# A change to a kernel

A Trainium2 kernel in Tile. Each change is traced through the code before it is run; then its result is given, and at the end why.

## The reference

~~~python
import math
import jax, jax.numpy as jnp
from jax import lax
import numpy as np
D_MODEL = 2048
BATCH = 1
SEQ = 512
DEPTH = 1
MIX_WIDTH = D_MODEL
ATTN_WIDTH = MIX_WIDTH // 2
CONV_WIDTH = MIX_WIDTH - ATTN_WIDTH
N_HEADS = 8
HEAD_DIM = ATTN_WIDTH // N_HEADS
QK_DIM = HEAD_DIM // 2
CONV_K = 3
D_FF = ((8 * D_MODEL + 3 * 256 - 1) // (3 * 256)) * 256
N_BUCKETS = 32
MAX_DISTANCE = 128
Q_BLOCK = 128
NORM_EPS = 1e-6
SUBLN_EPS = 1e-5
IN_COLS = 3 * ATTN_WIDTH + 3 * CONV_WIDTH
kernel_name = "hybrid_diffattn_shortconv_sandwich"
def rms_norm(x, g, eps=NORM_EPS):
    xf = x.astype(jnp.float32)
    y = xf * lax.rsqrt(jnp.mean(xf * xf, axis=-1, keepdims=True) + eps)
    return (y * g.astype(jnp.float32)).astype(x.dtype)
def rel_bucket(dist):
    n = jnp.maximum(dist, 0)
    max_exact = N_BUCKETS // 2
    nf = jnp.maximum(n, max_exact).astype(jnp.float32)
    large = max_exact + (jnp.log(nf / max_exact) / math.log(MAX_DISTANCE / max_exact)
                         * (N_BUCKETS - max_exact)).astype(jnp.int32)
    large = jnp.minimum(large, N_BUCKETS - 1)
    return jnp.where(n < max_exact, n, large)
def diff_attention(q, k, v, lam, rel_bias):
    b, s = q.shape[0], q.shape[1]
    nb = s // Q_BLOCK
    scale = QK_DIM ** -0.5
    k_pos = jnp.arange(s, dtype=jnp.int32)
    q_blocks = q.reshape(b, nb, Q_BLOCK, N_HEADS, 2, QK_DIM).transpose(1, 0, 2, 3, 4, 5)
    starts = jnp.arange(nb, dtype=jnp.int32) * Q_BLOCK
    def block(args):
        q_blk, start = args
        q_pos = start + jnp.arange(Q_BLOCK, dtype=jnp.int32)
        dist = q_pos[:, None] - k_pos[None, :]
        bias = jnp.transpose(rel_bias[rel_bucket(dist)], (2, 0, 1)).astype(jnp.float32)
        logits = jnp.einsum('bqhcd,bkhcd->bhcqk', q_blk, k).astype(jnp.float32) * scale
        logits = logits + bias[None, :, None]
        logits = jnp.where(dist >= 0, logits, -jnp.inf)
        p = jax.nn.softmax(logits, axis=-1)
        w = (p[:, :, 0] - lam * p[:, :, 1]).astype(v.dtype)
        return jnp.einsum('bhqk,bkhe->bqhe', w, v)
    o = lax.map(block, (q_blocks, starts))
    return o.transpose(1, 0, 2, 3, 4).reshape(b, s, N_HEADS, HEAD_DIM)
def short_conv(h, w):
    return lax.conv_general_dilated(
        h, w[:, None, :].astype(h.dtype), window_strides=(1,),
        padding=[(CONV_K - 1, 0)], dimension_numbers=('NWC', 'WIO', 'NWC'),
        feature_group_count=h.shape[-1])
def setup_inputs(seed: int = 0) -> dict:
    key = jax.random.key(seed)
    ks = jax.random.split(key, 20)
    f32 = jnp.float32
    nrm = lambda k, shape, s: jax.random.normal(k, shape, f32) * s
    gain = lambda k, shape: 1.0 + 0.05 * jax.random.normal(k, shape, f32)
    return {
        "x": jax.random.normal(ks[0], (BATCH, SEQ, D_MODEL), f32),
        "w_in": nrm(ks[1], (DEPTH, D_MODEL, IN_COLS), D_MODEL ** -0.5),
        "w_out": nrm(ks[2], (DEPTH, MIX_WIDTH, D_MODEL), MIX_WIDTH ** -0.5),
        "lambda_q1": nrm(ks[3], (DEPTH, QK_DIM), 0.1),
        "lambda_k1": nrm(ks[4], (DEPTH, QK_DIM), 0.1),
        "lambda_q2": nrm(ks[5], (DEPTH, QK_DIM), 0.1),
        "lambda_k2": nrm(ks[6], (DEPTH, QK_DIM), 0.1),
        "subln_gain": gain(ks[7], (DEPTH, HEAD_DIM)),
        "conv_w": nrm(ks[8], (DEPTH, CONV_K, CONV_WIDTH), CONV_K ** -0.5),
        "conv_norm_gain": gain(ks[9], (DEPTH, CONV_WIDTH)),
        "rel_bias": nrm(ks[10], (N_BUCKETS, N_HEADS), 0.5),
        "w_gate": nrm(ks[11], (DEPTH, D_MODEL, D_FF), D_MODEL ** -0.5),
        "w_up": nrm(ks[12], (DEPTH, D_MODEL, D_FF), D_MODEL ** -0.5),
        "w_down": nrm(ks[13], (DEPTH, D_FF, D_MODEL), D_FF ** -0.5),
        "norm_mix_pre": gain(ks[14], (DEPTH, D_MODEL)),
        "norm_mix_post": gain(ks[15], (DEPTH, D_MODEL)),
        "norm_ffn_pre": gain(ks[16], (DEPTH, D_MODEL)),
        "norm_ffn_post": gain(ks[17], (DEPTH, D_MODEL)),
    }
def reference(x, w_in, w_out, lambda_q1, lambda_k1, lambda_q2, lambda_k2, subln_gain,
              conv_w, conv_norm_gain, rel_bias, w_gate, w_up, w_down,
              norm_mix_pre, norm_mix_post, norm_ffn_pre, norm_ffn_post):
    b, s, _ = x.shape
    A, C = ATTN_WIDTH, CONV_WIDTH
    split_at = [A, 2 * A, 3 * A, 3 * A + C, 3 * A + 2 * C]
    for l in range(DEPTH):
        lambda_init = 0.8 - 0.6 * math.exp(-0.3 * l)
        hn = rms_norm(x, norm_mix_pre[l])
        proj = hn @ w_in[l]
        q, k, v, gate_b, gate_c, hc = jnp.split(proj, split_at, axis=-1)
        q = q.reshape(b, s, N_HEADS, 2, QK_DIM)
        k = k.reshape(b, s, N_HEADS, 2, QK_DIM)
        v = v.reshape(b, s, N_HEADS, HEAD_DIM)
        lam = (jnp.exp(jnp.sum(lambda_q1[l].astype(jnp.float32) * lambda_k1[l].astype(jnp.float32)))
               - jnp.exp(jnp.sum(lambda_q2[l].astype(jnp.float32) * lambda_k2[l].astype(jnp.float32)))
               + lambda_init)
        a = diff_attention(q, k, v, lam, rel_bias)
        a = rms_norm(a, subln_gain[l], SUBLN_EPS) * (1.0 - lambda_init)
        a = a.reshape(b, s, A)
        c = gate_b * short_conv(gate_c * hc, conv_w[l])
        c = rms_norm(c, conv_norm_gain[l])
        mix = jnp.concatenate([a, c], axis=-1) @ w_out[l]
        x = x + rms_norm(mix, norm_mix_post[l])
        hn = rms_norm(x, norm_ffn_pre[l])
        f = (jax.nn.silu(hn @ w_gate[l]) * (hn @ w_up[l])) @ w_down[l]
        x = x + rms_norm(f, norm_ffn_post[l])
    return x
_drawn_inputs = setup_inputs
def setup_inputs(seed=0):
    import zlib
    import numpy as np
    out = dict(_drawn_inputs(seed))
    spreads = {}
    factors = {'lambda_q1': 3.938, 'lambda_k1': 2.858, 'lambda_q2': 8.0}
    for name, (base, spread) in spreads.items():
        noise = np.random.default_rng([zlib.crc32(name.encode()), seed]).standard_normal(out[name].shape)
        drawn = base * np.exp(spread * noise) if base else spread * noise
        out[name] = __import__('jax').numpy.asarray(drawn.astype(out[name].dtype))
    for name, factor in factors.items():
        out[name] = (out[name] * factor).astype(out[name].dtype)
    return out
~~~

## The kernel

This version passes the check below. Lines that stand in the diff are not repeated here, as marked.

~~~python
# ... lines 1 to 4 stand in the diff
import concourse.tile as tile
from concourse import mybir
from concourse._compat import with_exitstack
from concourse.masks import make_identity
F32 = mybir.dt.float32
F32R = mybir.dt.float32r
AF = mybir.ActivationFunctionType
ALU = mybir.AluOpType
PSUM = bass.MemoryType.PSUM
DRAM = bass.MemoryType.DRAM
P = 128
D = 2048
S = 512
NT = S // P
KC = D // P
A = 1024
NH = 8
HD = 128
QK = 64
FF = 5632
G = 4
NB = 32
MAX_DISTANCE = 128
VL = 640
EPS = 1e-6
SUB_EPS = 1e-5
LAMBDA_INIT = 0.8 - 0.6 * math.exp(-0.3 * 0)
SCALE = QK**-0.5
MASKED = -3.0e38
def bucket_rows():
    dist = S - 1 - np.arange(VL)
    n = np.maximum(dist, 0)
    exact = NB // 2
    nf = np.maximum(n, exact).astype(np.float32)
    large = exact + (np.log(nf / exact) / math.log(MAX_DISTANCE / exact) * (NB - exact)).astype(np.int32)
    b = np.where(n < exact, n, np.minimum(large, NB - 1))
    rows = np.zeros((NB, VL), np.float32)
    live = dist >= 0
    rows[b[live], np.arange(VL)[live]] = 1.0 / SCALE
    return rows
@with_exitstack
def trunk(ctx: ExitStack, tc: tile.TileContext, a, out):
    nc = tc.nc
    w_in, w_out, w_gate, w_up, w_down = (a[n][0] for n in ("w_in", "w_out", "w_gate", "w_up", "w_down"))
    x = a["x"][0]
    out = out[0]
    const = ctx.enter_context(tc.tile_pool(name="const", bufs=1))
    small = ctx.enter_context(tc.tile_pool(name="small", bufs=4))
    wp = ctx.enter_context(tc.tile_pool(name="wp", bufs=2))
    dram = ctx.enter_context(tc.tile_pool(name="dram", bufs=1, space=DRAM))
    ps = ctx.enter_context(tc.tile_pool(name="ps", bufs=4, space=PSUM))
    def mm_bank(name):
        return ps.tile([P, 512], F32, tag="mm", name=name)
    def aux_bank(name):
        return ps.tile([P, 512], F32, tag="aux", name=name)
    act_hi = const.tile([P, NT, KC, P], F32R, name="act_hi")
    act_lo = const.tile([P, NT, KC, P], F32R, name="act_lo")
    ident = const.tile([P, P], F32, name="ident")
    make_identity(nc, ident)
    ones = const.tile([P, P], F32, name="ones")
    nc.gpsimd.memset(ones, 1.0)
    mhalf = const.tile([P, 4], F32, name="mhalf")
    nc.gpsimd.memset(mhalf, -0.5)
    def split(hi, lo, src):
        nc.scalar.copy(hi, src)
        nc.vector.tensor_tensor(out=lo, in0=src, in1=hi.bitcast(F32), op=ALU.subtract)
    def rsqrt_mean(ss, n, width, eps, name):
        v = small.tile([P, n], F32, tag=f"v{n}", name=f"v_{name}")
        nc.vector.tensor_scalar(out=v, in0=ss, scalar1=1.0 / width, scalar2=eps, op0=ALU.mult, op1=ALU.add)
        r = small.tile([P, n], F32, tag=f"r{n}", name=f"r_{name}")
        nc.gpsimd.tensor_tensor(out=r, in0=v, in1=mhalf[:, :n], op=ALU.pow)
        return r
    def gain_rows(pool, name):
# ... lines 78 to 117 stand in the diff
        for t in range(NT):
            xt = sp.tile([P, D], F32, tag="x", bufs=NT, name=f"x_{t}")
            nc.sync.dma_start(xt, x[t * P : (t + 1) * P, :])
            xts.append(xt)
            if t == 0:
                gB = gain_rows(sp, "norm_mix_pre")
        oh = sp.tile([NB, VL], F32, tag="oh", name="oh")
        nc.sync.dma_start(oh, a["bucket_rows"])
        rb = sp.tile([NB, NH], F32, tag="rb", name="rb")
        nc.sync.dma_start(rb, a["rel_bias"])
        vec = sp.tile([NH, VL], F32, tag="vec", name="vec")
        for i in range(2):
            b = aux_bank(f"pvec_{i}")
            nc.tensor.matmul(b[:NH, : VL // 2], lhsT=rb, rhs=oh[:, i * (VL // 2) : (i + 1) * (VL // 2)], start=True, stop=True)
            nc.vector.tensor_copy(vec[:, i * (VL // 2) : (i + 1) * (VL // 2)], b[:NH, : VL // 2])
        d1 = dram.tile([NH, VL], F32, name="d1")
# ... lines 134 to 144 stand in the diff
    lamd = const.tile([P, 2], F32, name="lamd")
    lamj = const.tile([P, 2, QK], F32, name="lamj")
    for i in range(2):
        nc.vector.tensor_tensor_reduce(
            out=lamj[:, i, :], in0=lamv[:, 2 * i, :], in1=lamv[:, 2 * i + 1, :], scale=1.0, scalar=0.0,
            op0=ALU.mult, op1=ALU.add, accum_out=lamd[:, i : i + 1],
        )
    lame = const.tile([P, 2], F32, name="lame")
    nc.scalar.activation(lame, lamd, AF.Exp)
    nlam = const.tile([P, 1], F32, name="nlam")
    nc.vector.tensor_sub(nlam, lame[:, 1:2], lame[:, 0:1])
    nc.vector.tensor_scalar_add(nlam, nlam, -LAMBDA_INIT)
    gsub = const.tile([P, 1], F32, name="gsub")
    nc.sync.dma_start(gsub, a["subln_gain"].rearrange("o e -> e o"))
    nc.vector.tensor_scalar_mul(gsub, gsub, 1.0 - LAMBDA_INIT)
    gcv = const.tile([P, 8], F32, name="gcv")
    cw = const.tile([P, 3, 8], F32, name="cw")
    with nc.allow_non_contiguous_dma(reason="a few small vectors"):
        nc.sync.dma_start(gcv, a["conv_norm_gain"][0].rearrange("(j p) -> p j", p=P))
        for i in range(3):
            nc.sync.dma_start(cw[:, i, :], a["conv_w"][0, i].rearrange("(j p) -> p j", p=P))
    at = ctx.enter_context(ExitStack())
    ap_ = at.enter_context(tc.tile_pool(name="attn", bufs=1))
    aT = ap_.tile([P, NH, S], F32, name="aT")
# ... lines 169 to 176 stand in the diff
                for k in range(4):
                    kc = 4 * q4 + k
# ... lines 179 to 190 stand in the diff
                    for k in range(8):
                        kc = 8 * half + k
                        cs = slice(j * P, (j + 1) * P)
# ... lines 194 to 202 stand in the diff
            h = 2 * hp + j
            hi = ap_.tile([P, S], F32R, tag=f"{which}hi", bufs=2, name=f"{which}hi_{h}")
            lo = ap_.tile([P, S], F32R, tag=f"{which}lo", bufs=2, name=f"{which}lo_{h}")
# ... lines 206 to 271 stand in the diff
        nc.scalar.activation(aT[:, h, :], pt, AF.Copy, scale=gsub)
    held = {}
    def done_h(j, b):
        t = ap_.tile([P, S], F32, tag="hs", bufs=2, name=f"hs_{j}")
        nc.scalar.copy(t, b)
        held[j] = t
    def done_c(jj):
        def done(j, b):
            u = ap_.tile([P, S + 2], F32, tag="u", bufs=1, name=f"u_{jj}_{j}")
            nc.gpsimd.memset(u[:, 0:2], 0.0)
            nc.vector.tensor_mul(u[:, 2:], b, held.pop(j))
            y = ap_.tile([P, S], F32, tag="y", bufs=2, name=f"y_{jj}_{j}")
            n = 2 * jj + j
            nc.vector.tensor_scalar_mul(y, u[:, 2 : S + 2], cw[:, 2, n : n + 1])
            for i in (1, 0):
                nc.vector.scalar_tensor_tensor(
                    out=y, in0=u[:, i : S + i], scalar=cw[:, i, n : n + 1], in1=y, op0=ALU.mult, op1=ALU.add
                )
            held["y", j] = y
        return done
    def done_b(jj):
        def done(j, b):
            n = 2 * jj + j
            y = held.pop(("y", j))
            nc.vector.tensor_mul(y, b, y)
            if n == 0:
                nc.scalar.activation(sqacc, y, AF.Square)
            else:
                sq = ap_.tile([P, S], F32, tag="hs", bufs=2, name=f"sq_{n}")
                nc.scalar.activation(sq, y, AF.Square)
# ... lines 302 to 447 stand in the diff
    "conv_norm_gain", "rel_bias", "w_gate", "w_up", "w_down", "norm_mix_pre", "norm_mix_post",
    "norm_ffn_pre", "norm_ffn_post",
]
def kernel(**inputs):
    import concourse.bacc as bacc
    from concourse.bass_utils import run_bass_kernel_spmd
    nc = bacc.Bacc("TRN2", target_bir_lowering=False, num_devices=1, dynamic_dma_scratch_size=1024)
    arrays = {f"in_{n}": np.ascontiguousarray(inputs[n]) for n in _INS}
    arrays["in_bucket_rows"] = bucket_rows()
    args = {
        n[3:]: nc.dram_tensor(n, v.shape, mybir.dt.from_np(v.dtype), kind="ExternalInput").ap()
        for n, v in arrays.items()
    }
    out = nc.dram_tensor("out", (1, S, D), F32, kind="ExternalOutput").ap()
    with tile.TileContext(nc) as tc:
        trunk(tc, args, out)
    r = run_bass_kernel_spmd(nc, [arrays], core_ids=[0])
    return r.results[0]["out"]
~~~

## The check

Each version is built for the chip and then run in the instruction-level simulator with its race detector on. The run must end, and the outputs must be finite and agree with the reference within bounds. A version can fail by a data race, a semaphore race, a deadlock, NaN or inf, wrong values, a read of memory that it has not written, or a refusal by the build. The simulator fills memory that was never written with NaN and refuses most reads of bytes that still belong to an earlier tile. Tile gives a tile its slot at its first write; tiles of one tag take their slots in the order in which the code first writes them, while other ready work may be reordered; a deadlock over slots is found when the kernel is built.

## Change 1, to the kernel above

~~~diff
--- before.py
+++ after.py
@@ -1,4 +1,5 @@
 import math
+from collections import deque
 from contextlib import ExitStack
 import numpy as np
 import concourse.bass as bass
@@ -78,40 +79,61 @@
         t = pool.tile([P, D], F32, tag="gain", name=f"g_{name}")
         nc.sync.dma_start(t, a[name][0:1, :].broadcast_to([P, D]))
         return t
-    def load_chunk(src, n, m, name):
+    def load_chunk(src, n, m, name, parts=None):
         raw = wp.tile([P, n, m], F32, tag="raw", name=f"raw_{name}")
         nc.sync.dma_start(raw, src.rearrange("(n p) m -> p n m", p=P))
-        hi = wp.tile([P, n, m], F32R, tag="hi", name=f"hi_{name}")
-        lo = wp.tile([P, n, m], F32R, tag="lo", name=f"lo_{name}")
+        if parts is None:
+            hi = wp.tile([P, n, m], F32R, tag="hi", name=f"hi_{name}")
+            lo = wp.tile([P, n, m], F32R, tag="lo", name=f"lo_{name}")
+        else:
+            hi, lo = parts(name)
         split(hi, lo, raw)
         return hi, lo
     def mm3(o, lhi, llo, rhi, rlo, start, stop):
         nc.tensor.matmul(o, lhsT=lhi, rhs=rhi, start=start, stop=False)
         nc.tensor.matmul(o, lhsT=lhi, rhs=rlo, start=False, stop=False)
         nc.tensor.matmul(o, lhsT=llo, rhs=rhi, start=False, stop=stop)
-    def norm_to_act(xn, t, xt, ss, gB, name):
-        r = rsqrt_mean(ss, 1, D, EPS, name)
-        nc.vector.scalar_tensor_tensor(out=xn, in0=xt, scalar=r, in1=gB, op0=ALU.mult, op1=ALU.mult)
-        for k4 in range(KC // 4):
-            b = aux_bank(f"pt_{name}_{k4}")
-            for i in range(4):
-                k = 4 * k4 + i
-                nc.tensor.transpose(b[:, i * P : (i + 1) * P], xn[:, k * P : (k + 1) * P], ident)
-            sl = slice(4 * k4, 4 * k4 + 4)
-            split(
-                act_hi[:, t, sl, :].rearrange("p k n -> p (k n)"),
-                act_lo[:, t, sl, :].rearrange("p k n -> p (k n)"),
-                b,
-            )
+    def to_act(t, xn, k4, name):
+        b = aux_bank(f"pt_{name}_{k4}")
+        for i in range(4):
+            k = 4 * k4 + i
+            nc.tensor.transpose(b[:, i * P : (i + 1) * P], xn[:, k * P : (k + 1) * P], ident)
+        sl = slice(4 * k4, 4 * k4 + 4)
+        split(
+            act_hi[:, t, sl, :].rearrange("p k n -> p (k n)"),
+            act_lo[:, t, sl, :].rearrange("p k n -> p (k n)"),
+            b,
+        )
+    def scale_rows(xn, xt, r, gB, k4):
+        cs = slice(k4 * 512, (k4 + 1) * 512)
+        nc.vector.scalar_tensor_tensor(
+            out=xn[:, cs], in0=xt[:, cs], scalar=r, in1=gB[:, cs], op0=ALU.mult, op1=ALU.mult
+        )
     jobs = []
-    def run_jobs(ahead=1):
-        loaded = {}
-        for i in range(len(jobs)):
-            for j in range(i, min(i + ahead + 1, len(jobs))):
-                if j not in loaded:
-                    loaded[j] = load_chunk(*jobs[j][0])
-            jobs[i][1](*loaded.pop(i))
-        jobs.clear()
+    side = deque()
+    def add_job(specs, go, ahead=1):
+        jobs.append((specs, go, ahead))
+    def side_step():
+        while side:
+            try:
+                next(side[0])
+                return
+            except StopIteration:
+                side.popleft()
+    def run_jobs():
+        specs = [(i, s) for i, (ss, _, _) in enumerate(jobs) for s in ss]
+        loaded = {i: [] for i in range(len(jobs))}
+        at = due = 0
+        for i, (ss, go, ahead) in enumerate(jobs):
+            due += len(ss)
+            while at < min(due + ahead, len(specs)):
+                j, sp_ = specs[at]
+                loaded[j].append(load_chunk(*sp_))
+                at += 1
+            for _ in go(loaded.pop(i)):
+                side_step()
+        while side:
+            side_step()
     start = tc.tile_pool(name="start", bufs=1)
     with start as sp:
         xts = []
@@ -134,11 +156,35 @@
         nc.sync.dma_start(d1, vec)
         d2 = dram.tile([P, NH, VL], F32, name="d2")
         nc.sync.dma_start(d2, bass.AP(d1.tensor, d1.offset, [[0, P], [VL, NH], [1, VL]]))
-        for t in range(NT):
-            junk = sp.tile([P, D], F32, tag="junk", bufs=2, name=f"junk_{t}")
+        def part(n):
+            def parts(name):
+                return (
+                    sp.tile([P, 4, 512], F32R, tag=f"hi{n}", name=f"hi_{name}"),
+                    sp.tile([P, 4, 512], F32R, tag=f"lo{n}", name=f"lo_{name}"),
+                )
+            return parts
+        def v_spec(cg, q4):
+            c0 = 2 * A + cg * 512
+            return w_in[q4 * 512 : (q4 + 1) * 512, c0 : c0 + 512], 4, 512, f"v{cg}_{q4}"
+        vb = [mm_bank(f"pv_0_{t}") for t in range(NT)]
+        vch = []
+        def v_part(t, q4):
+            for k in range(4):
+                kc = 4 * q4 + k
+                mm3(vb[t], act_hi[:, t, kc, :], act_lo[:, t, kc, :], vch[q4][0][:, k, :], vch[q4][1][:, k, :], kc == 0, kc == KC - 1)
+        for t in range(NT):
+            xn = sp.tile([P, D], F32, tag="xn", bufs=2, name=f"xn_{t}")
             ss = small.tile([P, 1], F32, tag="ss1", name=f"ss_{t}")
-            nc.scalar.activation(junk, xts[t], AF.Square, accum_out=ss)
-            norm_to_act(junk, t, xts[t], ss, gB, f"pre{t}")
+            nc.scalar.activation(xn, xts[t], AF.Square, accum_out=ss)
+            r = rsqrt_mean(ss, 1, D, EPS, f"pre{t}")
+            for k4 in range(4):
+                scale_rows(xn, xts[t], r, gB, k4)
+                to_act(t, xn, k4, f"pre{t}")
+            vch.append(load_chunk(*v_spec(0, t), part(t) if t < 2 else None))
+            for q4 in range(t):
+                v_part(t, q4)
+            for t2 in range(t + 1):
+                v_part(t2, t)
     lamv = const.tile([P, 4, QK], F32, name="lamv")
     for i, n in enumerate(("lambda_q1", "lambda_k1", "lambda_q2", "lambda_k2")):
         nc.sync.dma_start(lamv[:, i, :], a[n][0:1, :].broadcast_to([P, QK]))
@@ -169,8 +215,11 @@
     cT = ap_.tile([P, 8, S], F32, name="cT")
     v_sb = ap_.tile([P, NT, A], F32, name="v_sb")
     sqacc = ap_.tile([P, S], F32, name="sqacc")
+    for t in range(NT):
+        nc.scalar.copy(v_sb[:, t, :512], vb[t])
     def job_v(cg, q4, banks):
-        def go(hi, lo):
+        def go(ch):
+            (hi, lo), = ch
             for t in range(NT):
                 if q4 == 0:
                     banks.append(mm_bank(f"pv_{cg}_{t}"))
@@ -179,12 +228,15 @@
                     mm3(banks[t], act_hi[:, t, kc, :], act_lo[:, t, kc, :], hi[:, k, :], lo[:, k, :], kc == 0, kc == KC - 1)
                 if q4 == 3:
                     nc.scalar.copy(v_sb[:, t, cg * 512 : (cg + 1) * 512], banks[t])
-        c0 = 2 * A + cg * 512
-        jobs.append(((w_in[q4 * 512 : (q4 + 1) * 512, c0 : c0 + 512], 4, 512, f"v{cg}_{q4}"), go))
-    def job_cols(w, c0, name, done):
+                yield
+        add_job([v_spec(cg, q4)], go)
+    def col_spec(w, c0, half, name):
+        return w[half * 1024 : (half + 1) * 1024, c0 : c0 + 256], 8, 256, f"{name}_{half}"
+    def job_cols(w, c0, name, done, after=None):
         banks = []
         def part(half):
-            def go(hi, lo):
+            def go(ch):
+                (hi, lo), = ch
                 for j in range(2):
                     if half == 0:
                         banks.append(mm_bank(f"pc_{name}_{j}"))
@@ -194,9 +246,30 @@
                         mm3(banks[j], hi[:, k, cs], lo[:, k, cs], act_hi[:, :, kc, :], act_lo[:, :, kc, :], kc == 0, kc == KC - 1)
                     if half == 1:
                         done(j, banks[j])
+                    yield
+                if half == 1 and after is not None:
+                    side.append(after())
             return go
         for half in range(2):
-            jobs.append(((w[half * 1024 : (half + 1) * 1024, c0 : c0 + 256], 8, 256, f"{name}_{half}"), part(half)))
+            add_job([col_spec(w, c0, half, name)], part(half))
+    def job_cols_late(w, c0, name, done):
+        def go(ch):
+            banks = [mm_bank(f"pc_{name}_{j}") for j in range(2)]
+            for n, ts in enumerate((slice(0, NT - 1), slice(NT - 1, NT))):
+                cols = slice(ts.start * P, ts.stop * P)
+                for half, (hi, lo) in enumerate(ch):
+                    for j in range(2):
+                        for k in range(8):
+                            kc = 8 * half + k
+                            cs = slice(j * P, (j + 1) * P)
+                            mm3(
+                                banks[j][:, cols], hi[:, k, cs], lo[:, k, cs], act_hi[:, ts, kc, :], act_lo[:, ts, kc, :],
+                                kc == 0, kc == KC - 1,
+                            )
+                        if n == 1 and half == 1:
+                            done(j, banks[j])
+                        yield
+        add_job([col_spec(w, c0, half, name) for half in range(2)], go)
     qk = {}
     def done_qk(which, hp):
         def done(j, b):
@@ -206,66 +279,93 @@
             split(hi, lo, b)
             qk[which, h] = (hi, lo)
         return done
-    def attention(h):
-        (qhi, qlo), (khi, klo) = qk.pop(("q", h)), qk.pop(("k", h))
-        bt = ap_.tile([P, S], F32, tag="bt", bufs=2, name=f"bt_{h}")
-        nc.sync.dma_start(bt, bass.AP(d2.tensor, d2.offset + h * VL + P - 1, [[NH * VL - 1, P], [1, S]]))
-        nc.gpsimd.affine_select(
-            out=bt[:, S - P :], in_=bt[:, S - P :], pattern=[[-1, P]], compare_op=ALU.is_ge, fill=MASKED,
-            base=0, channel_multiplier=1,
+    def heads(hs):
+        at_ = [(h, qt) for h in hs for qt in range(NT)]
+        st = {}
+        for i in range(len(at_) + 3):
+            if i < len(at_):
+                scores(*at_[i], st)
+            if 1 <= i <= len(at_):
+                weights(*at_[i - 1], st)
+            if 2 <= i <= len(at_) + 1:
+                values(*at_[i - 2], st)
+            if 3 <= i and at_[i - 3][1] == NT - 1:
+                head_out(at_[i - 3][0], st)
+            yield
+    def scores(h, qt, st):
+        if qt == 0:
+            bt = ap_.tile([P, S], F32, tag="bt", bufs=2, name=f"bt_{h}")
+            nc.sync.dma_start(bt, bass.AP(d2.tensor, d2.offset + h * VL + P - 1, [[NH * VL - 1, P], [1, S]]))
+            nc.gpsimd.affine_select(
+                out=bt[:, S - P :], in_=bt[:, S - P :], pattern=[[-1, P]], compare_op=ALU.is_ge, fill=MASKED,
+                base=0, channel_multiplier=1,
+            )
+            vhi = ap_.tile([P, NT, HD], F32R, tag="vhi", bufs=2, name=f"vhi_{h}")
+            vlo = ap_.tile([P, NT, HD], F32R, tag="vlo", bufs=2, name=f"vlo_{h}")
+            split(vhi, vlo, v_sb[:, :, h * HD : (h + 1) * HD])
+            st["bt", h], st["v", h] = bt, (vhi, vlo)
+        (qhi, qlo), (khi, klo), bt = qk["q", h], qk["k", h], st["bt", h]
+        n = (qt + 1) * P
+        qs = slice(qt * P, n)
+        pss = [aux_bank(f"pss_{h}_{qt}_{c}") for c in range(2)]
+        ops = [(qhi, khi), (qhi, klo), (qlo, khi)]
+        for i, (l, r) in enumerate(ops):
+            for c in range(2):
+                cs = slice(c * QK, (c + 1) * QK)
+                nc.tensor.matmul(pss[c][:, :n], lhsT=l[cs, qs], rhs=r[cs, :n], start=i == 0, stop=i == 2)
+        e = ap_.tile([P, 2, S], F32, tag="e", bufs=2, name=f"e_{h}_{qt}")
+        mx = small.tile([P, 2], F32, tag="mx", name=f"mx_{h}_{qt}")
+        sm = small.tile([P, 2], F32, tag="sm", name=f"sm_{h}_{qt}")
+        for c in range(2):
+            nc.vector.tensor_tensor_reduce(
+                out=e[:, c, :n], in0=pss[c][:, :n], in1=bt[:, S - n :], scale=1.0, scalar=MASKED,
+                op0=ALU.add, op1=ALU.max, accum_out=mx[:, c : c + 1],
+            )
+        nc.vector.tensor_scalar_mul(mx, mx, -SCALE)
+        for c in range(2):
+            nc.scalar.activation(
+                e[:, c, :n], e[:, c, :n], AF.Exp, bias=mx[:, c : c + 1], scale=SCALE, accum_out=sm[:, c : c + 1]
+            )
+        rs = small.tile([P, 2], F32, tag="rs", name=f"rs_{h}_{qt}")
+        nc.vector.reciprocal(rs, sm)
+        nc.vector.tensor_mul(rs[:, 1:2], rs[:, 1:2], nlam)
+        nc.vector.tensor_scalar_mul(e[:, 1, :n], e[:, 1, :n], rs[:, 1:2])
+        nc.vector.scalar_tensor_tensor(
+            out=e[:, 0, :n], in0=e[:, 0, :n], scalar=rs[:, 0:1], in1=e[:, 1, :n], op0=ALU.mult, op1=ALU.add
         )
-        vhi = ap_.tile([P, NT, HD], F32R, tag="vhi", bufs=2, name=f"vhi_{h}")
-        vlo = ap_.tile([P, NT, HD], F32R, tag="vlo", bufs=2, name=f"vlo_{h}")
-        split(vhi, vlo, v_sb[:, :, h * HD : (h + 1) * HD])
-        pa = aux_bank(f"pa_{h}")
+        st["e", h, qt] = e
+    def weights(h, qt, st):
+        n = (qt + 1) * P
+        e = st.pop(("e", h, qt))
+        pt = aux_bank(f"ptw_{h}_{qt}")
+        for kt in range(qt + 1):
+            ks = slice(kt * P, (kt + 1) * P)
+            nc.tensor.transpose(pt[:, ks], e[:, 0, ks], ident)
+        whi = ap_.tile([P, S], F32R, tag="whi", bufs=2, name=f"whi_{h}_{qt}")
+        wlo = ap_.tile([P, S], F32R, tag="wlo", bufs=2, name=f"wlo_{h}_{qt}")
+        split(whi[:, :n], wlo[:, :n], pt[:, :n])
+        st["w", h, qt] = whi, wlo
+    def values(h, qt, st):
+        if qt == 0:
+            st["pa", h] = aux_bank(f"pa_{h}")
+        pa, (vhi, vlo), (whi, wlo) = st["pa", h], st["v", h], st.pop(("w", h, qt))
+        qs = slice(qt * P, (qt + 1) * P)
+        for kt in range(qt + 1):
+            ks = slice(kt * P, (kt + 1) * P)
+            mm3(pa[:, qs], whi[:, ks], wlo[:, ks], vhi[:, kt, :], vlo[:, kt, :], kt == 0, kt == qt)
+        if qt < NT - 1:
+            return
+        an = ap_.tile([P, NT, HD], F32, tag="an", name=f"an_{h}")
         ssa = small.tile([P, NT], F32, tag="ssa", name=f"ssa_{h}")
-        for qt in range(NT):
-            n = (qt + 1) * P
-            qs = slice(qt * P, n)
-            pss = [aux_bank(f"pss_{h}_{qt}_{c}") for c in range(2)]
-            ops = [(qhi, khi), (qhi, klo), (qlo, khi)]
-            for i, (l, r) in enumerate(ops):
-                for c in range(2):
-                    cs = slice(c * QK, (c + 1) * QK)
-                    nc.tensor.matmul(pss[c][:, :n], lhsT=l[cs, qs], rhs=r[cs, :n], start=i == 0, stop=i == 2)
-            e = ap_.tile([P, 2, S], F32, tag="e", bufs=2, name=f"e_{h}_{qt}")
-            mx = small.tile([P, 2], F32, tag="mx", name=f"mx_{h}_{qt}")
-            sm = small.tile([P, 2], F32, tag="sm", name=f"sm_{h}_{qt}")
-            for c in range(2):
-                nc.vector.tensor_tensor_reduce(
-                    out=e[:, c, :n], in0=pss[c][:, :n], in1=bt[:, S - n :], scale=1.0, scalar=MASKED,
-                    op0=ALU.add, op1=ALU.max, accum_out=mx[:, c : c + 1],
-                )
-            nc.vector.tensor_scalar_mul(mx, mx, -SCALE)
-            for c in range(2):
-                nc.scalar.activation(
-                    e[:, c, :n], e[:, c, :n], AF.Exp, bias=mx[:, c : c + 1], scale=SCALE, accum_out=sm[:, c : c + 1]
-                )
-            rs = small.tile([P, 2], F32, tag="rs", name=f"rs_{h}_{qt}")
-            nc.vector.reciprocal(rs, sm)
-            nc.vector.tensor_mul(rs[:, 1:2], rs[:, 1:2], nlam)
-            nc.vector.tensor_scalar_mul(e[:, 1, :n], e[:, 1, :n], rs[:, 1:2])
-            nc.vector.scalar_tensor_tensor(
-                out=e[:, 0, :n], in0=e[:, 0, :n], scalar=rs[:, 0:1], in1=e[:, 1, :n], op0=ALU.mult, op1=ALU.add
-            )
-            pt = aux_bank(f"ptw_{h}_{qt}")
-            for kt in range(qt + 1):
-                ks = slice(kt * P, (kt + 1) * P)
-                nc.tensor.transpose(pt[:, ks], e[:, 0, ks], ident)
-            whi = ap_.tile([P, S], F32R, tag="whi", bufs=2, name=f"whi_{h}_{qt}")
-            wlo = ap_.tile([P, S], F32R, tag="wlo", bufs=2, name=f"wlo_{h}_{qt}")
-            split(whi[:, :n], wlo[:, :n], pt[:, :n])
-            for kt in range(qt + 1):
-                ks = slice(kt * P, (kt + 1) * P)
-                mm3(pa[:, qs], whi[:, ks], wlo[:, ks], vhi[:, kt, :], vlo[:, kt, :], kt == 0, kt == qt)
-        an = ap_.tile([P, NT, HD], F32, tag="an", name=f"an_{h}")
-        for qt in range(NT):
-            qs = slice(qt * P, (qt + 1) * P)
-            nc.scalar.activation(an[:, qt, :], pa[:, qs], AF.Square, accum_out=ssa[:, qt : qt + 1])
+        for t in range(NT):
+            nc.scalar.activation(an[:, t, :], pa[:, t * P : (t + 1) * P], AF.Square, accum_out=ssa[:, t : t + 1])
         r = rsqrt_mean(ssa, NT, HD, SUB_EPS, f"sub{h}")
         nc.vector.tensor_tensor(
             out=an, in0=pa.rearrange("p (t e) -> p t e", e=HD), in1=r[:, :, None].broadcast_to([P, NT, HD]), op=ALU.mult
         )
+        st["an", h] = an
+    def head_out(h, st):
+        an = st.pop(("an", h))
         pt = aux_bank(f"pta_{h}")
         for t in range(NT):
             nc.tensor.transpose(pt[:, t * P : (t + 1) * P], an[:, t, :], ident)
@@ -302,146 +402,189 @@
                 nc.vector.tensor_add(sqacc, sqacc, sq)
             nc.vector.tensor_scalar_mul(cT[:, n, :], y, gcv[:, n : n + 1])
         return done
-    for cg in range(2):
-        banks = []
-        for q4 in range(4):
-            job_v(cg, q4, banks)
+    banks = []
+    for q4 in range(4):
+        job_v(1, q4, banks)
     for p in range(4):
         job_cols(w_in, p * 256, f"q{p}", done_qk("q", p))
-        job_cols(w_in, A + p * 256, f"k{p}", done_qk("k", p))
+        job_cols(w_in, A + p * 256, f"k{p}", done_qk("k", p), after=lambda p=p: heads((2 * p, 2 * p + 1)))
         job_cols(w_in, 3 * A + 2 * A + p * 256, f"h{p}", done_h)
-        def then(spec, go, p=p):
-            def both(hi, lo):
-                go(hi, lo)
-                attention(2 * p)
-                attention(2 * p + 1)
-            return spec, both
-        i = len(jobs) - 2
         job_cols(w_in, 3 * A + A + p * 256, f"c{p}", done_c(p))
         job_cols(w_in, 3 * A + p * 256, f"b{p}", done_b(p))
-        jobs[i] = then(*jobs[i])
-    run_jobs()
-    p4 = aux_bank("p4")
-    for t in range(NT):
-        nc.tensor.matmul(p4[:, t : t + 1], lhsT=sqacc[:, t * P : (t + 1) * P], rhs=ones[:, 0:1], start=True, stop=True)
-    rc = rsqrt_mean(p4[:, :NT], NT, 1024, EPS, "conv")
-    dg = ap_.tile([P, NT, P], F32, tag="y", bufs=2, name="dg")
-    for t in range(NT):
-        nc.vector.tensor_scalar_mul(dg[:, t, :], ident, rc[:, t : t + 1])
-    prc = aux_bank("prc")
-    nc.tensor.matmul(prc, lhsT=ones, rhs=dg.rearrange("p t n -> p (t n)"), start=True, stop=True)
     def as_tokens(t):
         return t.rearrange("p (t n) -> p t n", n=P)
-    for k in range(8):
-        split(act_hi[:, :, k, :], act_lo[:, :, k, :], as_tokens(aT[:, k, :]))
-    for k in range(8):
-        nc.vector.tensor_mul(cT[:, k, :], prc, cT[:, k, :])
-        split(act_hi[:, :, 8 + k, :], act_lo[:, :, 8 + k, :], as_tokens(cT[:, k, :]))
-    at.close()
-    fp = ctx.enter_context(tc.tile_pool(name="ffn", bufs=1))
-    macc = fp.tile([P, NT, D], F32, name="macc")
+    def conv_norm():
+        p4 = aux_bank("p4")
+        for t in range(NT):
+            nc.tensor.matmul(p4[:, t : t + 1], lhsT=sqacc[:, t * P : (t + 1) * P], rhs=ones[:, 0:1], start=True, stop=True)
+        rc = rsqrt_mean(p4[:, :NT], NT, 1024, EPS, "conv")
+        dg = ap_.tile([P, NT, P], F32, tag="y", bufs=2, name="dg")
+        for t in range(NT):
+            nc.vector.tensor_scalar_mul(dg[:, t, :], ident, rc[:, t : t + 1])
+        yield
+        prc = aux_bank("prc")
+        nc.tensor.matmul(prc, lhsT=ones, rhs=dg.rearrange("p t n -> p (t n)"), start=True, stop=True)
+        for k in range(8):
+            nc.vector.tensor_mul(cT[:, k, :], prc, cT[:, k, :])
+            split(act_hi[:, :, 8 + k, :], act_lo[:, :, 8 + k, :], as_tokens(cT[:, k, :]))
+        at.close()
+        yield
+    def to_mix(_):
+        while side:
+            side_step()
+        for k in range(8):
+            split(act_hi[:, :, k, :], act_lo[:, :, k, :], as_tokens(aT[:, k, :]))
+        side.append(conv_norm())
+        return
+        yield
+    add_job([], to_mix)
+    late = {}
+    ss4 = [small.tile([P, 4], F32, tag="ss4", name=f"ss4_{t}") for t in range(NT)]
     x1d = dram.tile([NT, P, D], F32, name="x1d")
-    gpost = gain_rows(fp, "norm_mix_post")
-    gpre = fp.tile([P, D], F32, tag="gain2", name="gpre")
-    nc.sync.dma_start(gpre, a["norm_ffn_pre"][0:1, :].broadcast_to([P, D]))
-    ss4 = [small.tile([P, 4], F32, tag="ss4", name=f"ss4_{t}") for t in range(NT)]
+    def open_ffn(_):
+        fp = late["fp"] = ctx.enter_context(tc.tile_pool(name="ffn", bufs=1))
+        late["macc"] = fp.tile([P, NT, D], F32, name="macc")
+        late["post"] = gain_rows(fp, "norm_mix_post")
+        late["pre"] = fp.tile([P, D], F32, tag="gain2", name="gpre")
+        nc.sync.dma_start(late["pre"], a["norm_ffn_pre"][0:1, :].broadcast_to([P, D]))
+        return
+        yield
+    def h_parts(name):
+        return tuple(late["fp"].tile([P, G, S], F32R, tag=t, bufs=2, name=f"{t}_{name}") for t in ("hhi", "hlo"))
     def evac_mix(cg, t, b):
+        macc = late["macc"]
         cs = slice(cg * 512, (cg + 1) * 512)
         nc.scalar.activation(macc[:, t, cs], b, AF.Square, accum_out=ss4[t][:, cg : cg + 1])
-        nc.vector.tensor_mul(macc[:, t, cs], b, gpost[:, cs])
+        nc.vector.tensor_mul(macc[:, t, cs], b, late["post"][:, cs])
     def residual(t):
-        xt = fp.tile([P, D], F32, tag="xio", bufs=2, name=f"xr_{t}")
+        macc = late["macc"][:, t, :]
+        xt = late["fp"].tile([P, D], F32, tag="xio", bufs=2, name=f"xr_{t}")
         nc.sync.dma_start(xt, x[t * P : (t + 1) * P, :])
         ss = small.tile([P, 1], F32, tag="ss1", name=f"ssm_{t}")
         nc.vector.reduce_sum(ss, ss4[t], axis=mybir.AxisListType.X)
         r = rsqrt_mean(ss, 1, D, EPS, f"mix{t}")
-        nc.vector.scalar_tensor_tensor(out=xt, in0=macc[:, t, :], scalar=r, in1=xt, op0=ALU.mult, op1=ALU.add)
-        nc.scalar.dma_start(x1d[t], xt)
-        ss2 = small.tile([P, 1], F32, tag="ss1", name=f"ssx_{t}")
-        nc.scalar.activation(macc[:, t, :], xt, AF.Square, accum_out=ss2)
-        norm_to_act(macc[:, t, :], t, xt, ss2, gpre, f"ffn{t}")
+        sx = small.tile([P, 4], F32, tag="ss4b", name=f"ssx_{t}")
+        for c in range(4):
+            cs = slice(c * 512, (c + 1) * 512)
+            nc.vector.scalar_tensor_tensor(out=xt[:, cs], in0=macc[:, cs], scalar=r, in1=xt[:, cs], op0=ALU.mult, op1=ALU.add)
+            nc.scalar.activation(macc[:, cs], xt[:, cs], AF.Square, accum_out=sx[:, c : c + 1])
+        nc.sync.dma_start(x1d[t], xt)
+        ss2 = small.tile([P, 1], F32, tag="ss1", name=f"ssn_{t}")
+        nc.vector.reduce_sum(ss2, sx, axis=mybir.AxisListType.X)
+        r2 = rsqrt_mean(ss2, 1, D, EPS, f"ffn{t}")
+        yield
+        yield
+        for k4 in range(4):
+            scale_rows(macc, xt, r2, late["pre"], k4)
+        yield
+        for k4 in range(4):
+            to_act(t, macc, k4, f"ffn{t}")
+            if k4 % 2:
+                yield
+    def out_spec(cg, q4, parts=None):
+        return w_out[q4 * 512 : (q4 + 1) * 512, cg * 512 : (cg + 1) * 512], 4, 512, f"o{cg}_{q4}", parts
+    def out_part(b, t, q4, hi, lo, first, last_):
+        for k in range(4):
+            kc = 4 * q4 + k
+            mm3(b, act_hi[:, t, kc, :], act_lo[:, t, kc, :], hi[:, k, :], lo[:, k, :], first and k == 0, last_ and k == 3)
     def job_out(cg, q4, banks):
-        def go(hi, lo):
+        def go(ch):
             for t in range(NT):
                 if q4 == 0:
                     banks.append(mm_bank(f"po_{cg}_{t}"))
-                for k in range(4):
-                    kc = 4 * q4 + k
-                    mm3(banks[t], act_hi[:, t, kc, :], act_lo[:, t, kc, :], hi[:, k, :], lo[:, k, :], kc == 0, kc == KC - 1)
+                out_part(banks[t], t, q4, *ch[0], q4 == 0, q4 == 3)
                 if q4 == 3:
                     evac_mix(cg, t, banks[t])
-                    if cg == 3:
-                        residual(t)
-        jobs.append(((w_out[q4 * 512 : (q4 + 1) * 512, cg * 512 : (cg + 1) * 512], 4, 512, f"o{cg}_{q4}"), go))
-    for cg in range(4):
+                yield
+        add_job([out_spec(cg, q4)], go, ahead=2 if (cg, q4) == (2, 3) else 1)
+    def out_last(ch):
+        for t in range(NT):
+            b = mm_bank(f"po_3_{t}")
+            order = (0, 1, 2, 3) if t < NT - 1 else (0, 3, 1, 2)
+            for i, q4 in enumerate(order):
+                out_part(b, t, q4, *ch[q4], i == 0, i == 3)
+                if i == 3:
+                    evac_mix(3, t, b)
+                    side.append(residual(t))
+                yield
+    for cg in range(3):
         banks = []
         for q4 in range(4):
             job_out(cg, q4, banks)
+            if (cg, q4) == (0, 2):
+                add_job([], open_ffn)
+    add_job([out_spec(3, q4, h_parts if q4 in (1, 2) else None) for q4 in range(4)], out_last)
     NG = FF // (G * P)
     hts = {}
     fin = {}
     def done_gate(j, b):
-        s = fp.tile([P, S], F32, tag="sg", bufs=2, name=f"sg_{j}")
+        s = late["fp"].tile([P, S], F32, tag="sg", bufs=2, name=f"sg_{j}")
         nc.scalar.activation(s, b, AF.Silu)
         held["g", j] = s
     def done_up(g, pr):
         def done(j, b):
             if (g, "hi") not in hts:
-                hts[g, "hi"] = fp.tile([P, G, S], F32R, tag="hhi", bufs=2, name=f"hhi_{g}")
-                hts[g, "lo"] = fp.tile([P, G, S], F32R, tag="hlo", bufs=2, name=f"hlo_{g}")
+                hts[g, "hi"], hts[g, "lo"] = h_parts(f"h{g}")
             s = held.pop(("g", j))
             nc.vector.tensor_mul(s, b, s)
             split(hts[g, "hi"][:, 2 * pr + j, :], hts[g, "lo"][:, 2 * pr + j, :], s)
         return done
+    def down_spec(g, cg, parts=None):
+        return w_down[g * G * P : (g + 1) * G * P, cg * 512 : (cg + 1) * 512], G, 512, f"d{g}_{cg}", parts
+    def down_part(g, cg, t, hi, lo):
+        hhi, hlo = hts[g, "hi"], hts[g, "lo"]
+        b = aux_bank(f"pd_{g}_{cg}_{t}")
+        for k in range(G):
+            ts = slice(t * P, (t + 1) * P)
+            mm3(b, hhi[:, k, ts], hlo[:, k, ts], hi[:, k, :], lo[:, k, :], k == 0, k == G - 1)
+        m = late["macc"][:, t, cg * 512 : (cg + 1) * 512]
+        if g == 0:
+            nc.vector.tensor_copy(m, b)
+        else:
+            nc.vector.tensor_add(m, m, b)
     def job_down(g, cg):
-        cs = slice(cg * 512, (cg + 1) * 512)
-        def go(hi, lo):
-            hhi, hlo = hts[g, "hi"], hts[g, "lo"]
-            if g == NG - 1 and cg == 0:
-                fin["g"] = fp.tile([P, D], F32, tag="gain", name="gfin")
-                nc.sync.dma_start(fin["g"], a["norm_ffn_post"][0:1, :].broadcast_to([P, D]))
+        def go(ch):
             for t in range(NT):
-                b = aux_bank(f"pd_{g}_{cg}_{t}")
-                for k in range(G):
-                    ts = slice(t * P, (t + 1) * P)
-                    mm3(b, hhi[:, k, ts], hlo[:, k, ts], hi[:, k, :], lo[:, k, :], k == 0, k == G - 1)
-                m = macc[:, t, cs]
-                if g == 0:
-                    nc.vector.tensor_copy(m, b)
-                else:
-                    nc.vector.tensor_add(m, m, b)
-                if g == NG - 1:
-                    last(t, cg)
-        jobs.append(((w_down[g * G * P : (g + 1) * G * P, cs], G, 512, f"d{g}_{cg}"), go))
-    def last(t, cg):
-        cs = slice(cg * 512, (cg + 1) * 512)
-        if cg == 0:
-            fin["ss", t] = small.tile([P, 4], F32, tag="ss4", name=f"ssf_{t}")
-        j = fp.tile([P, S], F32, tag="sg", bufs=2, name=f"fj_{t}_{cg}")
-        nc.scalar.activation(j, macc[:, t, cs], AF.Square, accum_out=fin["ss", t][:, cg : cg + 1])
-        nc.gpsimd.tensor_mul(macc[:, t, cs], macc[:, t, cs], fin["g"][:, cs])
-        if cg == 3:
+                down_part(g, cg, t, *ch[0])
+                yield
+        add_job([down_spec(g, cg)], go)
+    def act_parts(_):
+        return tuple(x_[:, 0, :, :].rearrange("p (a b) n -> p a (b n)", b=4) for x_ in (act_hi, act_lo))
+    def down_last(ch):
+        fp, macc = late["fp"], late["macc"]
+        gfin = fp.tile([P, D], F32, tag="gain", name="gfin")
+        nc.sync.dma_start(gfin, a["norm_ffn_post"][0:1, :].broadcast_to([P, D]))
+        for t in range(NT):
             xt = fp.tile([P, D], F32, tag="xio", bufs=2, name=f"x1_{t}")
             nc.sync.dma_start(xt, x1d[t])
+            ssf = small.tile([P, 4], F32, tag="ss4", name=f"ssf_{t}")
+            for cg in range(4):
+                cs = slice(cg * 512, (cg + 1) * 512)
+                m = macc[:, t, cs]
+                down_part(NG - 1, cg, t, *ch[cg])
+                j = fp.tile([P, S], F32, tag="sg", bufs=2, name=f"fj_{t}_{cg}")
+                nc.scalar.activation(j, m, AF.Square, accum_out=ssf[:, cg : cg + 1])
+                nc.gpsimd.tensor_mul(m, m, gfin[:, cs])
+                yield
             ss = small.tile([P, 1], F32, tag="ss1", name=f"ssl_{t}")
-            nc.vector.reduce_sum(ss, fin["ss", t], axis=mybir.AxisListType.X)
+            nc.vector.reduce_sum(ss, ssf, axis=mybir.AxisListType.X)
             r = rsqrt_mean(ss, 1, D, EPS, f"fin{t}")
-            for c in range(2):
-                c2 = slice(c * 1024, (c + 1) * 1024)
+            for c in range(4):
+                cs = slice(c * 512, (c + 1) * 512)
                 nc.vector.scalar_tensor_tensor(
-                    out=xt[:, c2], in0=macc[:, t, c2], scalar=r, in1=xt[:, c2], op0=ALU.mult, op1=ALU.add
+                    out=xt[:, cs], in0=macc[:, t, cs], scalar=r, in1=xt[:, cs], op0=ALU.mult, op1=ALU.add
                 )
-                nc.sync.dma_start(out[t * P : (t + 1) * P, c2], xt[:, c2])
+                if c % 2:
+                    nc.sync.dma_start(out[t * P : (t + 1) * P, (c - 1) * 512 : (c + 1) * 512], xt[:, (c - 1) * 512 : (c + 1) * 512])
     for g in range(NG):
         for pr in range(2):
             c0 = g * G * P + pr * 256
-            job_cols(w_gate, c0, f"g{g}_{pr}", done_gate)
+            (job_cols_late if (g, pr) == (0, 0) else job_cols)(w_gate, c0, f"g{g}_{pr}", done_gate)
             job_cols(w_up, c0, f"u{g}_{pr}", done_up(g, pr))
             if pr == 0 and g > 0:
                 for cg in range(4):
                     job_down(g - 1, cg)
-    for cg in range(4):
-        job_down(NG - 1, cg)
+    add_job([down_spec(NG - 1, cg, (None, h_parts, act_parts, None)[cg]) for cg in range(4)], down_last)
     run_jobs()
 _INS = [
     "x", "w_in", "w_out", "lambda_q1", "lambda_k1", "lambda_q2", "lambda_k2", "subln_gain", "conv_w",
~~~

### Trace

1. The hunks in order.
- `load_chunk` gains `parts`, so hi/lo may go to other tags.
- `norm_to_act` splits into `scale_rows` and `to_act`.
- `run_jobs` takes generators, a lookahead per job and a `side` deque.
- The start phase adds `xn` (2 bufs), `hi0/lo0/hi1/lo1`, and V column group 0 in four `mm` banks.
- `job_v`, `job_cols` yield; `job_cols_late` takes two specs and splits tokens into 0..383 and 384..511.
- Attention becomes `heads`, a skewed pipeline over `aux`.
- `conv_norm`, `to_mix`, `open_ffn` turn into side work or jobs; `at.close()` moves into a generator.
- `residual` becomes a generator; `out_last` puts two chunks in `hhi/hlo`; `down_last` also borrows `hhi/hlo` and `act_hi/act_lo` at t=0.

2. Space. Start pool: x 32768, gain 8192, oh 2560, rb 32, vec 2560, xn 16384, four parts 32768: 95264 bytes. Const 68384, wp 49152 and small 11 tags × 4 × 32 = 1408 give 118944, total 214208. The attention phase is tighter: aT, cT, v_sb 49152; sqacc 2048; q/k 16384; bt 4096; vhi/vlo 8192; e 8192; whi/wlo 8192; an 2048; hs 4096; u 2080 padded; y 4096: 108576. With 118944 that is 227520. The partition has 229376, less the requested 1024 scratch and small reserves: about 228,200. It fits by about 700; the diff adds only `ss4b`, 128 bytes. The ffn pool is 102400, smaller.

3. V in the start phase. For t=0: `v_part(0,0)`. For t=2: `v_part(2,0)`, `v_part(2,1)`, then `v_part(0..2,2)`. For t=3: bank 3 gets q4 0,1,2,3 and the others get q4 3. Each bank starts at kc 0 and ends at kc 15, and `to_act(t, ...)` is traced before any read of row block t. Four `mm` banks are live, with `aux` for transposes. The copies to `v_sb[:, t, :512]` precede every `heads`. Clean.

4. Attention pipeline. Does a later q tile steal a slot still to be read? `heads` for a pair has 8+3 = 11 steps, appended after the last k yield. The h, c and b jobs give 12 yields, so all 11 are traced before the next `done_qk`. `e` and `w` have two buffers with a one-step skew. `pa_h` has its last read traced at i=5 and `pa_{h+1}` is first written at i=6. The `aux` peak is two scores, one transpose and one `pa`: four slots. For p=3, `to_mix` drains `side` first. No cycle appears.

5. Conv norm. After `to_mix`, job (0,0) reads only kc 0..3, from aT. Its first yield runs the statistics, its second writes kc 8..15 and closes the pool. Job (0,2) is the first reader of kc 8, traced later. `open_ffn` comes before (0,3), whose `evac_mix` is the first use of `late["macc"]`. These orders hold.

6. Slots around `out_last`. o3_0 and o3_3 take the wp slots, o3_1 and o3_2 both `hhi/hlo` slots. The lookahead chunk g0_0_0 must wait for o3_0, whose last reader is in `out_last` and needs no later hi/lo tile; other ready work can pass. The first h tile comes after. No deadlock is found.

7. Does every `to_act(t, ...)` of the FFN norm come before the reads in `job_cols_late`? Dependencies follow traced order, so this must be counted. The segments of `residual`: s1 sums and the residual add up to the first `yield`; s2 nothing; s3 `scale_rows`; s4 `to_act` k4=0,1 (kc 0..7); s5 k4=2,3 (kc 8..15); then the end, which costs no step because `side_step` loops to the next generator after `popleft`.

8. Steps available in `out_last`. R0 is appended at t=0, i=3, and that yield runs R0 s1. At t=1, R0 s2, s3, s4, s5. At t=2: R1 s1, s2, s3, s4. At t=3: R1 s5, R2 s1, R2 s2, and at i=3 R3 is appended and R2 s3 runs. That is 13 steps; fifteen are needed for R0, R1 and R2. R2 s4 and s5 are not traced when `out_last` ends.

9. Does anything drain in between? `run_jobs` goes directly to the next job; `while side: side_step()` stands only after the loop over jobs. `to_mix` drains, but `job_cols_late` has no such line. Its generator issues `mm3(... act_hi[:, ts, kc, :] ...)` for n=0, half=0, j=0 before its first yield. With `ts = slice(0, 3)` it reads t=2, kc 0..7, still holding the mix activations. R2 s4 comes after that yield; the later transpose writes are merely ordered behind the read.

10. Continuing: n=0 half0 j1 sees kc 0..7 new, then R2 s5; half1 j0 is right, then R3 s1; half1 j1, then R3 s2. Now n=1 starts on t=3. Half0 j0 reads kc 0..7 stale, then R3 s3. Half0 j1 reads them stale too, then R3 s4. Half1 j0 reads kc 8..15 stale, then R3 s5. Only half1 j1 is current. So block t=3 has both gate column blocks wrong (j=0 wholly, j=1 in half the contraction), and block t=2 has j=0 wrong in half.

11. Could this be NaN or an unwritten read? `act_hi` and `act_lo` hold finite mix values, written by `to_mix` and `conv_norm`, each in one const tile never released. Nothing is refused. Size: for tokens 384..511, 256 of 5632 hidden columns have wrong gates, roughly a fifth of the FFN result in relative norm (square root of 0.045). `norm_ffn_post` brings that result to unit size before it is added, so errors near 0.1 to 0.2 spread over whole rows.

12. Remaining places. In the late job, n=1's `start` clears bits of a bank whose first columns are already finished; the Trainium skill's PSUM page says only bits clear, not data, so columns 0..383 survive. The `down_last` borrowings: `act_parts` is loaded after all gate/up reads are traced, and d10_1 takes the h9 slot after down(9) is done. `act_hi[:, 0]` reshapes to [P, 4, 512]. `x1d` is written before it is read. Nothing earlier fails.

13. Weighing: space, slots and pool lifetimes close. The step count of 13 against 15, and three stale passes on t=3, is fixed by traced order and holds on every schedule. Tile orders those accesses, so no race report is expected; the run should end with finite values well outside a reasonable bound.

Verdict before the run: it gives wrong values (chance of passing: 4 in 100).

### Result

The version gave wrong values.

~~~text
output 0 (1, 512, 2048): relative error 7.710e-02 (under 2e-2 is asked for); farthest at (0, 408, 1635): -1.978602409362793 for -0.7545940279960632
~~~

## Trying a fix

Steps 7 to 10 found it: relative error 7.710e-02 against 2e-2, farthest at token 408, inside the t=3 block 384..511 that reads most stale values. The repair is to finish R0 to R2 before pass n=0 and R3 before n=1, inside `job_cols_late`.

~~~diff
--- before.py
+++ after.py
@@ -258,4 +258,6 @@
             for n, ts in enumerate((slice(0, NT - 1), slice(NT - 1, NT))):
                 cols = slice(ts.start * P, ts.stop * P)
+                while len(side) > 1 - n:
+                    side_step()
                 for half, (hi, lo) in enumerate(ch):
                     for j in range(2):
~~~

At n=0 `side` holds R2 and R3; the loop traces R2 s4 and s5, then R3 s1 in the call that drops R2. The four yields of n=0 trace R3 s2 to s5, and the n=1 drain only retires R3. Every read then follows its `to_act`. No tile or byte is added and the side order stays. The remaining risk is a slot cycle, since n=1 now waits for R3 while `u0_0_0` waits for `g0_0_0`; R3 needs no `wp` slot. Chance of passing: 94 in 100.

The patched version passed the check.

The pass bears the cause out. By the count, the drain at n=0 alone moves the late `to_act` calls ahead of their reads; the one at n=1 traces no write and is a safeguard. The patched version was not run on a chip. To finish R2 before pass n=0 is a little more than needed: R2 s5 fills kc 8..15, which the first half of that pass does not read. `len(side) > 1 - n` assumes that R3 stands last. For p = 0 to 2, the 11 steps of `heads` fit into the 14 yields before the next `done_qk` (12 of the h, c and b jobs, two of the next q job), with no draining line; for p = 3, `to_mix` drains.

## Why change 1 failed

The rule comes from the code: a generator's writes exist only where it is stepped, and Tile follows traced order, so a late write merely waits behind the read. Before the change, `residual(t)` ran whole inside `job_out` and called `norm_to_act` there, ahead of any gate job. The matmuls with stale operands are part of the built program, so a chip would also compute wrong values (not run).

The trace in hindsight. The forecast was right. Steps 7 to 10 decided it, and their counts agree on recounting: 13 steps against 15, with one stale pass on t=2 and three on t=3. Step 11's "errors near 0.1 to 0.2" was an estimate; the run gives 7.710e-02 overall and about 1.22 at the worst element. The byte totals of step 2 add up to 227520 of about 228,200. Steps 6 and 12 found no deadlock or overlap; the failing run ended with values, and the patched version passed.

To carry over. When writes move into generators stepped at other jobs' yields, count segments against yields up to the first reader, and look for a line that drains the needed generator before that read.
